# A change to a kernel

A Trainium2 kernel in raw Bass. Each change is traced through the code before it is run; then its result is given, and at the end why.

## The inputs

From the reference program:

~~~python
D_MODEL = 1024
BATCH = 1
SEQ = 256
DEPTH = 2
D_FF = 2816
MLA_HEADS = 4
MLA_Q_LORA = 384
MLA_KV_LORA = 256
MLA_NOPE = 128
MLA_ROPE = 64
MLA_V = 128
MLA_W = MLA_HEADS * MLA_V
MLSTM_HEADS = 4
MLSTM_DH = 128
MLSTM_W = MLSTM_HEADS * MLSTM_DH
MLSTM_CONV = 4
RET_HEADS = 4
RET_DH = 128
RET_W = RET_HEADS * RET_DH
N_BRANCH = 3
Q_BLOCK = 128
CHUNK = 128
ROPE_THETA = 10000.0
NORM_EPS = 1e-5
NEG_INF = -1e30
DN_ALPHA = (2 * DEPTH) ** 0.25
DN_BETA = (8 * DEPTH) ** -0.25
IN_SPLITS = (MLA_Q_LORA, MLA_KV_LORA, MLA_ROPE,
             MLSTM_W, MLSTM_W, MLSTM_W,
             MLSTM_HEADS, MLSTM_HEADS, MLSTM_W,
             RET_W, RET_W, RET_W, RET_W,
             N_BRANCH * D_MODEL)
IN_COLS = sum(IN_SPLITS)
kernel_name = 'hybrid_mla_mlstm_retention_macaron_deepnorm'
~~~

The reference program's inputs, by name, type and shape:

~~~text
x: float32 [1, 256, 1024]
positions: int32 [1, 256]
ffn1_w_gate: float32 [2, 1024, 2816]
ffn1_w_up: float32 [2, 1024, 2816]
ffn1_w_down: float32 [2, 2816, 1024]
ln1_g: float32 [2, 1024]
ln1_b: float32 [2, 1024]
w_in: float32 [2, 1024, 7880]
mla_q_norm_g: float32 [2, 384]
mla_w_uq: float32 [2, 384, 768]
mla_kv_norm_g: float32 [2, 256]
mla_w_ukv: float32 [2, 256, 1024]
mlstm_conv_w: float32 [2, 4, 1024]
mlstm_conv_b: float32 [2, 1024]
mlstm_gate_b: float32 [2, 8]
mlstm_norm_g: float32 [2, 512]
ret_norm_g: float32 [2, 512]
w_br_mla: float32 [2, 512, 1024]
w_br_mlstm: float32 [2, 512, 1024]
w_br_ret: float32 [2, 512, 1024]
gate_b: float32 [2, 3, 1024]
w_out: float32 [2, 1024, 1024]
ln2_g: float32 [2, 1024]
ln2_b: float32 [2, 1024]
ffn2_w_gate: float32 [2, 1024, 2816]
ffn2_w_up: float32 [2, 1024, 2816]
ffn2_w_down: float32 [2, 2816, 1024]
ln3_g: float32 [2, 1024]
ln3_b: float32 [2, 1024]
~~~

## The kernel

This version passes the check below. Parts that the changes do not touch are left out, as marked.

~~~python
from contextlib import ExitStack
import concourse.bass as bass
import numpy as np
from concourse import mybir
F32 = mybir.dt.float32
F32R = mybir.dt.float32r
I32 = mybir.dt.int32
ALU = mybir.AluOpType
ACT = mybir.ActivationFunctionType
AX = mybir.AxisListType
P = 128
DEPTH, SEQ, D_MODEL, D_FF = 2, 256, 1024, 2816
TT = SEQ // P
KC = D_MODEL // P
HEADS, DH = 4, 128
ROPE = 64
# ... lines 17 to 21 left out
MLA_SCALE = (DH + ROPE) ** -0.5
# ... lines 23 to 47 left out
CONST_SIZES = dict(ident=P, ones=P, mask=384, pmask=384, decay=HEADS * 384, sel=HEADS * P,
# ... lines 49 to 60 left out
def constants():
# ... lines 62 to 65 left out
    c[:, at["ones"]:at["ones"] + P] = 1.0
# ... lines 67 to 79 left out
    for n, half in enumerate((DH // 2, ROPE // 2)):
# ... lines 81 to 86 left out
def build(nc, a):
# ... lines 88 to 104 left out
    cos_r, sin_r, cos_m, sin_m = (tables[:, n, :] for n in range(4))
# ... lines 106 to 111 left out
    xf = sb("xf", [P, KC, SEQ])
    r_rows, r_y, r_b, r_qk, r_rq, r_rk = (region(n) for n in (3072, 24576, 15360, 8192, 4096, 4096))
    r_u2, r_mv = region(22656), region(4 * TT * HEADS * (DH + 1))
    stats = sb("stats", [P, TT, 2, 6])
    mv = sb("mv", [P, TT, 2])
    std = sb("std", [P, TT])
    rstd = sb("rstd", [P, TT])
    shift = sb("shift", [P, TT])
# ... lines 120 to 122 left out
    a_col = sb("a_col", [P, 2, TT, HEADS])
# ... lines 124 to 129 left out
    z = place("z", [P, TT, D_MODEL], F32, r_u2)
# ... lines 131 to 136 left out
    rv = place("rv", [P, TT, HEADS * DH], F32, r_u2)
    rg = place("rg", [P, HEADS, TT, DH], F32, r_u2 + 4096)
    rot = place("rot", [P, 2 * SEQ], F32, r_u2 + 8320)
# ... lines 140 to 151 left out
    hq = place("hq", [P, 2, 2, TT], F32, r_rows + 576)
# ... lines 153 to 164 left out
    q_nope = place("q_nope", [P, HEADS, SEQ], F32, r_b + 1024)
    k_nope = place("k_nope", [P, HEADS, SEQ], F32, r_b + 7168)
    v_mla = place("v_mla", [P, TT, HEADS * DH], F32, r_b + 11264)
    hn = place("hn", [P, 4, 2 * SEQ], F32, r_b)
    mo = place("mo", [P, HEADS, TT, DH], F32, r_b + 8192)
# ... lines 170 to 172 left out
    ml_v = place("ml_v", [P, TT, HEADS, DH + 1], F32, r_mv)
# ... lines 174 to 181 left out
    ps = ctx.enter_context(nc.psum_tensor("ps", [P, 8, 512], F32))
# ... lines 183 to 188 left out
    ident, ones = C("ident"), C("ones")
    square_loaded, const_loaded = sem("square_loaded"), sem("const_loaded")
    x_loaded, out_stored = [sem(f"x_loaded{t}") for t in range(TT)], sem("out_stored")
    w_loaded = [sem(f"w_loaded{s}") for s in range(RING)]
    c2_loaded = sem("c2_loaded")
    w_hi, w_lo, w_used = sem("w_hi"), sem("w_lo"), sem("w_used")
# ... lines 195 to 212 left out
    lat_std, lat_rstd, lat_scaled = sem("lat_std"), sem("lat_rstd"), sem("lat_scaled")
    lat_hi, lat_lo = sem("lat_hi"), sem("lat_lo")
    rot_copied, rot_parts, rotated = sem("rot_copied"), sem("rot_parts"), sem("rotated")
    conv_pad, conv_copied, conv_tap, qk_silu = sem("conv_pad"), sem("conv_copied"), sem("conv_tap"), sem("qk_silu")
    q_copied, k_copied, v_copied = sem("q_copied"), sem("k_copied"), sem("v_copied")
# ... lines 218 to 234 left out
    def done_no(n):
        return n + 1
# ... lines 237 to 246 left out
    def unit(ring, n, lo=0, size=None):
        if ring is whi:
# ... lines 249 to 259 left out
    for n in range(1, N_UNITS):
        assert n % RING == 0 or shift_of(n - 1) <= shift_of(n)
    def nth_ffn(l, w):
        return 2 * l + w
    def step_no(l, w, j):
        return nth_ffn(l, w) * NF + j + 1
    def gate_no(l, w, j):
        return nth_ffn(l, w) * (NF - 1) + j
    def up_no(l, w, j):
        return nth_ffn(l, w) * (NF - 2) + j
    def tile_no(stage, t):
        return stage * TT + t + 1
    def half_no(stage, t, half):
        return (stage * TT + t) * 2 + half + 1
    MIX_SIZE = ([2048] * 4 + [KC * C2] + [2048] * 4 + [QC * 384] * 2 + [VC * 1024]
                + [2048] * (MIX_FIXED - 12 + MIX_LOOP + MIX_OUT))
    def size_of(n):
        k = n % U_LAYER - MIX_BASE
        return MIX_SIZE[k] if 0 <= k < U_MIX else UNIT
    def flat(ap):
        return ap.rearrange("p a b -> p (a b)")
    def halves(ap):
        return ap.rearrange("p (a b) -> p a b", a=2)
    def twice(table):
        return table.unsqueeze(1).broadcast_to([P, 2, SEQ])
    PROJ = ["c0", "c1", "c2", "qk0", "qk1", "qk2", "qk3", "qn0", "qr", "qn1", "kn0", "kn1", "v0", "v1",
# ... lines 286 to 291 stand in the diff
    GATE_BANK, BRANCH_BANK = (4, 5), (6, 7)
    FFN_GATE, FFN_UP, TILE_BANK = 6, 4, (6, 4)
    block = ctx.enter_context(nc.Block())
    @block.sync
    def _(sp):
        for s, n in ((gates_ready, 1), (branch_added, 1)):
            sp.sem_inc(s, n)
        def load_x(t):
            sp.dma_start(z[:, t, :], a["x"][0, t * P:(t + 1) * P, :]).then_inc(x_loaded[t], 16)
        load_x(0)
        def load(n, src, shape):
            if n >= RING:
                sp.wait_ge(w_used, done_no(freed_by(n)))
            sp.dma_start(unit(raw, n).rearrange("p (a b) -> p a b", a=shape[0]), src)\
              .then_inc(w_loaded[n % RING], 16)
        def chunks(src):
            return src.rearrange("(k p) n -> p k n", p=P)
        def load_in(l, m, lo, n):
            load(l * U_LAYER + MIX_BASE + m, chunks(a["w_in"][l, :, lo:lo + n]), (KC, n))
        def load_half(l, m, lo, half):
            rows = slice(half * D_MODEL // 2, (half + 1) * D_MODEL // 2)
            load(l * U_LAYER + MIX_BASE + m, chunks(a["w_in"][l, rows, lo:lo + 512]), (KC // 2, 512))
        def ffn(l, w):
            base = l * U_LAYER + FFN_BASE[w]
            wg, wu, wd = (a[f"ffn{w + 1}_w_{n}"] for n in ("gate", "up", "down"))
            def cols(src, f):
# ... lines 318 to 320 left out
            if l == w == 0:
                for n, src in enumerate((cols(wg, 0), cols(wu, 0))):
                    dst = unit(raw, n).rearrange("p (a b) -> p a b", a=KC)
                    sp.dma_start(dst[:, 0:KC // 2, :], src[:, 0:KC // 2, :]).then_inc(half_loaded[n], 16)
                    sp.dma_start(dst[:, KC // 2:, :], src[:, KC // 2:, :]).then_inc(w_loaded[n], 16)
# ... lines 326 to 335 left out
        def mixer(l):
# ... lines 337 to 343 left out
            dst = unit(raw, n).rearrange("p (a b) -> p a b", a=KC)
            for c0, lo, width in ((0, 512, 192), (192, C_GATES, 32), (C2 - HEADS, C_GATES + HEADS, HEADS)):
                sp.dma_start(dst[:, :, c0:c0 + width], chunks(a["w_in"][l, :, lo:lo + width]))\
# ... lines 347 to 370 left out
        for i, dst in enumerate((g_row, b_row)):
            sp.dma_start(dst[:, :], a["ln_rows"][DEPTH - 1, 2, i, :].partition_broadcast(P)).then_inc(rows_loaded, 16)
        for half in range(2 * TT):
# ... lines 374 to 376 left out
        sp.wait_ge(out_stored, 2 * TT * 16)
    @block.gpsimd
    def _(pool):
# ... lines 380 to 386 left out
        for n in range(4):
# ... lines 388 to 390 left out
            pool.tensor_scalar(ang[:, :], pos_f[:, :], C("invf", 1, n // 2), None, ALU.mult).then_inc(angle_step, 1)
            pool.wait_ge(angle_step, s0 + 1)
            pool.tensor_scalar(turns[:, :], ang[:, :], 1 / TWO_PI, quarter, ALU.mult, ALU.add).then_inc(angle_step, 1)
# ... lines 394 to 397 left out
            for i, part in enumerate((PI_A, PI_B, PI_C)):
                pool.wait_ge(angle_step, s0 + 4 + 2 * i)
                pool.tensor_scalar(whole[:, :], turns[:, :], part, None, ALU.mult).then_inc(angle_step, 1)
# ... lines 401 to 407 left out
        for n in (1, 3):
            pool.tensor_scalar(tables[:, n, :], tables[:, n, :], C("sign", 1, n // 2), None,
                               ALU.mult).then_inc(sign_ready, 1)
    @block.scalar
    def _(act):
        def hi(n):
            if n % U_LAYER == MIX_BASE + 4:
                act.wait_ge(c2_loaded, (n // U_LAYER + 1) * 48)
            else:
                act.wait_ge(w_loaded[n % RING], load_no(n) * 16)
            act.activation(unit(whi, n), unit(raw, n), ACT.Copy).then_inc(w_hi, 1)
        def ffn(l, w):
# ... lines 420 to 427 left out
            def gate_of(j):
# ... lines 429 to 431 left out
                act.activation(halves(gsum[:, :]), ps[:, FFN_GATE:FFN_GATE + 2, SEQ:], ACT.Copy).then_inc(gate_part, 1)
# ... lines 433 to 439 left out
            def up_of(j):
                act.wait_ge(w_used, done_no(base + 3 * j))
                act.activation(halves(usum[:, :]), ps[:, FFN_UP:FFN_UP + 2, SEQ:], ACT.Copy).then_inc(up_part, 1)
            if nth:
                hi(base + 2)
            tile_silu(0)
            hi(base + 3)
            tile_silu(1)
            hi(base + 4)
            for j in range(1, NF):
                hi(base + 3 * j + 2)
                gate_of(j)
                silu_of(j)
                if base + 3 * j + 3 < N_UNITS:
                    hi(base + 3 * j + 3)
                if j < NF - 1:
                    up_of(j)
                if base + 3 * j + 4 < N_UNITS:
                    hi(base + 3 * j + 4)
        def scale_x(stage, t):
            act.wait_ge(rows_turned, half_no(stage, t, 1))
            tok = slice(t * P, (t + 1) * P)
            for k in range(4, KC):
                src = ps[:, 5, (k - 4) * P:(k - 3) * P]
                if stage == 0:
                    last = act.activation(xf[:, k, tok], src, ACT.Copy)
                else:
                    l, w = (stage - 1) // 3, (stage - 1) % 3
                    last = act.activation(xf[:, k, tok], src, ACT.Identity, bias=par_col(l, "ln_b", 8 * w + k),
                                          scale=par_col(l, "ln_g", 8 * w + k))
            last.then_inc(x_upper, 1)
        def layer_norm(l, w):
            turn = l * 3 + w
            act.activation(warm[:, :], C("eps", 1), ACT.Sqrt)
            for t in range(TT):
                act.wait_ge(ln_var, tile_no(turn, t))
                act.activation(std[:, t:t + 1], mv[:, t, 1:2], ACT.Sqrt,
                               bias=C("eps", 1, 1)).then_inc(ln_std, 1)
                if turn == 3 * DEPTH - 1:
                    continue
                act.wait_ge(ln_shift, tile_no(turn, t))
                act.activation(z[:, t, 512:], ps[:, 2 * t + 1, :], ACT.Identity, bias=shift[:, t:t + 1],
                               scale=rstd[:, t:t + 1]).then_inc(rows_up, 1)
                scale_x(turn + 1, t)
        def mixer(l):
            m0 = l * U_LAYER + MIX_BASE
# ... lines 486 to 492 stand in the diff
                return last
            def exps(h):
                act.wait_ge(s_negmax, l * 4 + (h + 1))
                for q, (c0, c1) in enumerate(((0, P), (P, 3 * P))):
                    last = act.activation(sc[:, h % 2, c0:c1], sc[:, h % 2, c0:c1], ACT.Exp,
                                          bias=mx[:, h, q:q + 1], accum_out=rowsum[:, h, q:q + 1])
                last.then_inc(s_exp, 1)
            def pt_copy(h):
                act.wait_ge(p_turned, l * 4 + (h + 1))
                copy(pt[:, h % 2, :], f"T{h}", 0, 384).then_inc(p_copied, 1)
            def bc_copy(p):
                act.wait_ge(bc_done, l * 2 + (p + 1))
                copy(flat(bc[:, 2 * p:2 * p + 2, :]), f"bc{p}").then_inc(bc_copied, 1)
            def decay(h):
                act.wait_ge(decay_arg, l * 4 + (h + 1))
                act.activation(sc[:, h % 2, :], sc[:, h % 2, :], ACT.Exp, scale=-1.0).then_inc(decay_ready, 1)
            def gates(dst, t, job, func):
                return act.activation(dst[:, :, t, :], ps[:, BANK[job], :].rearrange("p (h d) -> p h d", h=HEADS), func)
            def head_std(g):
                act.wait_ge(h_var, l * 4 + (2 * g + 2))
                act.activation(hsd[:, 2 * g:2 * g + 2, :], hmv[:, 2 * g:2 * g + 2, :, 1], ACT.Sqrt,
                               bias=C("eps", 1)).then_inc(h_std, 1)
            hi(m0 + 2)
            hi(m0 + 3)
            if l == 0:
                act.wait_ge(sign_ready, 2)
                act.activation(tables[:, :, :], tables[:, :, :], ACT.Sin).then_inc(sin_ready, 1)
            hi(m0 + 4)
            hi(m0 + 5)
            act.wait_ge(w_used, done_no(m0 + 2))
            copy(flat(lat[:, 0:2, :]), "c0").then_inc(lat_copied, 1)
            hi(m0 + 6)
            act.wait_ge(w_used, done_no(m0 + 3))
            copy(flat(lat[:, 2:4, :]), "c1").then_inc(lat_copied, 1)
            hi(m0 + 7)
            act.wait_ge(w_used, done_no(m0 + 4))
            copy(lat[:, 4, :], "c2", 0, SEQ).then_inc(lat_copied, 1)
            for p0 in (0, ROPE):
                copy(rot[p0:p0 + ROPE, 0:SEQ], "c2", SEQ, SEQ, src=slice(0, ROPE))
            for i in range(4):
                p0, p1 = 32 * i, 32 * (1 - i % 2)
                last = copy(rot_sw[p0:p0 + 32, 0:SEQ], "c2", SEQ, SEQ, src=slice(p1, p1 + 32))
            last.then_inc(rot_copied, 1)
            act.activation(row_i[:, :], ps[ROPE:ROPE + HEADS, BANK["c2"], SEQ:], ACT.Identity,
                           bias=par_col(l, "i_b", 0)[ROPE:ROPE + HEADS, :])
            act.activation(row_f[:, :], ps[96:96 + HEADS, BANK["c2"], SEQ:], ACT.Identity,
                           bias=par_col(l, "f_b", 0)[96:96 + HEADS, :]).then_inc(f_pre, 1)
            hi(m0 + 8)
            act.wait_ge(lat_summed, l + 1)
            act.activation(lat_rs[:, 0:SEQ], ps[:, BANK["rms"], 0:SEQ], ACT.Sqrt, scale=1.0 / Q_LORA, bias=C("eps", 1))
            act.activation(lat_rs[:, SEQ:], ps[:, BANK["rms"], SEQ:], ACT.Sqrt, scale=1.0 / KV_LORA,
                           bias=C("eps", 1)).then_inc(lat_std, 1)
            for i in range(4):
                act.wait_ge(w_used, done_no(m0 + 5 + i))
                act.activation(conv_in[:, 2 * i:2 * i + 2, CONV - 1:PADW], halves(ps[:, BANK[f"qk{i}"], :]),
                               ACT.Copy).then_inc(conv_copied, 1)
                hi(m0 + 9 + i)
# ... lines 550 to 562 stand in the diff
            exps(0)
            exps(1)
            hi(m0 + 15)
            act.wait_ge(f_abs, l + 1)
            act.activation(row_t[:, :], row_t[:, :], ACT.Exp, scale=-1.0).then_inc(f_exp, 1)
            act.wait_ge(f_exp, l + 1)
            act.activation(row_t[:, :], row_t[:, :], ACT.Ln, bias=C("one")[0:HEADS, :]).then_inc(f_log, 1)
            pt_copy(0)
            pt_copy(1)
            act.wait_ge(conv_tap, l * 32 + 32)
            act.activation(ml_qk[:, 4:8, :], ml_qk[:, 4:8, :], ACT.Silu).then_inc(qk_silu, 1)
            hi(m0 + 16)
            act.wait_ge(gm_row_ready, l + 1)
            act.activation(row_m[:, SEQ:], row_t[:, :], ACT.Exp, scale=-1.0).then_inc(floor_ready, 1)
            act.wait_ge(w_used, done_no(m0 + 12))
            act.wait_ge(rotated, l * 6 + 2)
            swap("rq0", 64).then_inc(rot_copied, 1)
            exps(2)
            exps(3)
            hi(m0 + 17)
            act.wait_ge(w_used, done_no(m0 + 13))
            act.wait_ge(rotated, l * 6 + 3)
            swap("rq1", 64).then_inc(rot_copied, 1)
            act.wait_ge(mla_done, l * 2 + 1)
            pt_copy(2)
            pt_copy(3)
            hi(m0 + 18)
            bc_copy(0)
            act.wait_ge(w_used, done_no(m0 + 14))
            act.wait_ge(rotated, l * 6 + 4)
            swap("rk0", 64).then_inc(rot_copied, 1)
            decay(0)
            decay(1)
            hi(m0 + 19)
            act.wait_ge(w_used, done_no(m0 + 15))
            act.wait_ge(rotated, l * 6 + 5)
            swap("rk1", 64).then_inc(rot_copied, 1)
            hi(m0 + 20)
            bc_copy(1)
            hi(m0 + 21)
            decay(2)
            decay(3)
            hi(m0 + 22)
            hi(m0 + 23)
            act.wait_ge(w_used, done_no(m0 + 19))
            for t in range(TT):
                gates(mo, t, f"mo{t}", ACT.Sigmoid).then_inc(mo_ready, 1)
            head_std(0)
            hi(m0 + 24)
            hi(m0 + 25)
            act.wait_ge(w_used, done_no(m0 + 21))
            for t in range(TT):
                gates(rg, t, f"rg{t}", ACT.Silu).then_inc(rg_ready, 1)
            head_std(1)
            for b in range(3):
                turn = l * 3 + b
                for h in range(2):
                    for i in range(3):
                        hi(m0 + 26 + 6 * b + 3 * h + i)
# ... lines 622 to 631 left out
            hi(m0 + 44)
            hi(m0 + 45)
# ... lines 634 to 644 left out
        hi(2)
# ... lines 646 to 655 left out
    def _(dve):
# ... lines 657 to 659 left out
        def ffn(l, w):
            base = l * U_LAYER + FFN_BASE[w]
            nth = nth_ffn(l, w)
            def tile_product(t):
# ... lines 664 to 669 left out
                dve.scalar_tensor_tensor(out=hid[:, part], in0=ps[:, TILE_BANK[t] + 1, 0:SEQ], scalar=0.5 / ALPHA,
                                         in1=silu[:, part], op0=ALU.mult, op1=ALU.mult).then_inc(tok_hid, 1)
# ... lines 672 to 676 left out
            def gate_sum(j):
                dve.wait_ge(gate_part, gate_no(l, w, j))
                dve.tensor_tensor(halves(gsum[:, :]), ps[:, FFN_GATE:FFN_GATE + 2, 0:SEQ], halves(gsum[:, :]), ALU.add)\
                   .then_inc(gate_summed, 1)
            def product(j):
                if j < NF - 1:
                    dve.wait_ge(up_part, up_no(l, w, j))
                    dve.tensor_tensor(halves(usum[:, :]), ps[:, FFN_UP:FFN_UP + 2, 0:SEQ], halves(usum[:, :]), ALU.add)\
# ... lines 685 to 692 left out
                dve.scalar_tensor_tensor(out=hid[:, :], in0=up, scalar=0.5 / ALPHA, in1=silu[:, :],
                                         op0=ALU.mult, op1=ALU.mult).then_inc(prod_done, 1)
# ... lines 695 to 720 left out
        def split_x(stage, t, half):
            part, tok = slice(4 * half, 4 * half + 4), slice(t * P, (t + 1) * P)
            dve.tensor_copy(xhi[:, part, tok], xf[:, part, tok]).then_inc(x_hi, 1)
            dve.wait_ge(x_hi, half_no(stage, t, half))
            dve.tensor_tensor(xlo[:, part, tok], xf[:, part, tok], xhi[:, part, tok].bitcast(F32),
                              ALU.subtract).then_inc(x_ready, 1)
        def scale_x(stage, t):
            dve.wait_ge(rows_turned, half_no(stage, t, 0))
            tok = slice(t * P, (t + 1) * P)
            if stage == 0:
                last = dve.tensor_copy(xf[:, 0:4, tok], ps[:, 4, :].rearrange("p (k n) -> p k n", k=4))
            else:
                l, w = (stage - 1) // 3, (stage - 1) % 3
                for k in range(4):
                    last = dve.tensor_scalar(xf[:, k, tok], ps[:, 4, k * P:(k + 1) * P], par_col(l, "ln_g", 8 * w + k),
                                             par_col(l, "ln_b", 8 * w + k), ALU.mult, ALU.add)
# ... lines 737 to 739 left out
        def layer_norm(l, w):
# ... lines 741 to 748 left out
            def aggregate(t):
                dve.wait_ge(ln_stats, turn * 4 + (2 * t + 2))
                dve.bn_aggr(mv[:, t, :], flat(stats[:, t, :, :])).then_inc(ln_var, 1)
# ... lines 752 to 755 left out
            def store_rows(t):
                dve.wait_ge(rows_loaded, 32)
                dve.wait_ge(ln_var, tile_no(turn, t))
                for c in range(2):
# ... lines 760 to 762 left out
                    dve.scalar_tensor_tensor(out=z[:, t, part], in0=ps[:, 2 * t + c, :], scalar=mv[:, t, 0:1],
                                             in1=g_row[:, part], op0=ALU.subtract, op1=ALU.mult).then_inc(rows_scaled, 1)
                for c in range(2):
                    part = slice(512 * c, 512 * c + 512)
                    dve.wait_ge(rows_scaled, 2 * t + c + 1)
                    dve.scalar_tensor_tensor(out=z[:, t, part], in0=z[:, t, part], scalar=rstd[:, t:t + 1],
                                             in1=b_row[:, part], op0=ALU.mult, op1=ALU.add).then_inc(out_ready, 1)
            def normalise(t):
                dve.scalar_tensor_tensor(out=shift[:, t:t + 1], in0=mv[:, t, 0:1], scalar=-1.0, in1=rstd[:, t:t + 1],
                                         op0=ALU.mult, op1=ALU.mult).then_inc(ln_shift, 1)
                dve.tensor_scalar(z[:, t, 0:512], ps[:, 2 * t, :], mv[:, t, 0:1], rstd[:, t:t + 1],
                                  ALU.subtract, ALU.mult).then_inc(rows_lo, 1)
# ... lines 775 to 777 left out
            if last_turn:
                store_rows(0)
                measure(2)
                measure(3)
                aggregate(1)
                store_rows(1)
                return
            invert(0)
            normalise(0)
            scale_x(turn + 1, 0)
            measure(2)
            dve.wait_ge(x_upper, tile_no(turn + 1, 0))
            split_x(turn + 1, 0, 1)
            measure(3)
            aggregate(1)
            invert(1)
            normalise(1)
            scale_x(turn + 1, 1)
            dve.wait_ge(x_upper, tile_no(turn + 1, 1))
            split_x(turn + 1, 1, 1)
        def mixer(l):
            m0 = l * U_LAYER + MIX_BASE
            def stt(out, in0, scalar, op0, in1, op1):
                return dve.scalar_tensor_tensor(out=out, in0=in0, scalar=scalar, in1=in1, op0=op0, op1=op1)
            def rotate(r, dst, cos, sin, n=2):
                def wide(x):
# ... lines 804 to 811 stand in the diff
                    for i in range(2):
                        r_h = slice(ROPE * i, ROPE * i + ROPE)
                        last = dve.tensor_tensor(q_rope[r_h, i::2, :], wide(rot)[r_h], wide(rot_sw)[r_h], ALU.add)
                    last.then_inc(rotated, 1)
                else:
                    dve.tensor_tensor(dst, wide(rot), wide(rot_sw), ALU.add).then_inc(rotated, 1)
            def conv(i):
                dve.wait_ge(conv_copied, l * 4 + (i + 1))
                dve.wait_ge(conv_pad, l + 1)
                for n, tap in enumerate(range(CONV - 1, -1, -1)):
                    for c, j in enumerate((2 * i, 2 * i + 1)):
                        col = par_col(l, "conv_w", 8 * tap + j)
                        shifted = conv_in[:, j, tap:tap + SEQ]
                        if n == 0:
                            dve.tensor_scalar(ml_qk[:, j, :], shifted, col, par_col(l, "conv_b", j),
                                              ALU.mult, ALU.add).then_inc(conv_tap, 1)
                        else:
                            dve.wait_ge(conv_tap, l * 32 + (8 * i + 2 * (n - 1) + c + 1))
                            stt(ml_qk[:, j, :], shifted, col, ALU.mult, ml_qk[:, j, :], ALU.add).then_inc(conv_tap, 1)
            def scores(h):
                dve.wait_ge(s_done, l * 4 + (h + 1))
                if h >= 2:
                    dve.wait_ge(p_turned, l * 4 + (h - 1))
                stt(sc[:, h % 2, :], ps[:, BANK[f"S{h}"], 0:384], MLA_SCALE, ALU.mult, C("mask"),
                    ALU.add).then_inc(s_masked, 1)
                dve.wait_ge(s_masked, l * 4 + (h + 1))
# ... lines 838 to 841 left out
                dve.tensor_scalar(mx[:, h, :], mx[:, h, :], -1.0, None, ALU.mult).then_inc(s_negmax, 1)
            def probs(h):
# ... lines 844 to 846 left out
                for q, (c0, c1) in enumerate(((0, P), (P, 3 * P))):
                    last = dve.tensor_scalar(sc[:, h % 2, c0:c1], sc[:, h % 2, c0:c1], rinv[:, h, q:q + 1],
                                             None, ALU.mult)
                last.then_inc(s_probs, 1)
            def split_y(n, src):
                hi_p, lo_p = (flat(t[:, n // 2, 2 * (n % 2):2 * (n % 2) + 2, :]) for t in (yhi, ylo))
# ... lines 853 to 869 left out
            def weigh(h):
                dve.wait_ge(ml_scored, l * 4 + (h + 1))
                dve.wait_ge(decay_ready, l * 4 + (h + 1))
                stt(sc[:, h % 2, :], ps[:, BANK[f"mS{h}"], 0:384], HEAD_SCALE, ALU.mult, sc[:, h % 2, :],
                    ALU.mult).then_inc(ml_probs, 1)
            def ml_scale(n):
                for i in range(2):
                    den = ps[:, BANK[f"mpv{2 * n + i}"], DH::SEQ]
                    dve.wait_ge(ml_summed, l * 4 + (2 * n + i + 1))
                    stt(hq[:, n, i, :], den, -1.0, ALU.mult, a_col[:, 1, :, 2 * n + i], ALU.max).then_inc(den_step, 1)
# ... lines 880 to 886 left out
                for i in range(2):
                    num = halves(ps[:, BANK[f"mpv{2 * n + i}"], :])[:, :, 0:DH]
                    dve.tensor_tensor(halves(hn[:, n, i * SEQ:(i + 1) * SEQ]), num,
                                      hq[:, n, i, :].unsqueeze(2).broadcast_to([P, TT, DH]), ALU.mult)\
# ... lines 891 to 907 left out
            def head_norm(n):
                dve.wait_ge(h_rstd, l * 2 + (n // 2 + 1))
                for k in range(4):
                    last = dve.tensor_scalar(hn[:, n, k * DH:(k + 1) * DH], head_rows(n, k), hmv[:, n, k, 0:1],
                                             hsd[:, n, k:k + 1], ALU.subtract, ALU.mult)
# ... lines 913 to 916 left out
                dve.tensor_tensor(hn[:, n, :], hn[:, n, :], gates, ALU.mult).then_inc(h_ready, 1)
            def gain_out(n):
                dve.wait_ge(h_turned, l * 4 + (n + 1))
                for i in range(2):
                    hd = 2 * (n % 2) + i
                    src, g = ps[:, BANK[f"hT{n}"], i * SEQ:(i + 1) * SEQ], par_col(l, "ml_g" if n < 2 else "rt_g", hd)
                    last = dve.tensor_scalar(yhi[:, 1 + n // 2, hd, :], src, g, None, ALU.mult)
                last.then_inc(y_hi, 1)
                dve.wait_ge(y_hi, l * 6 + (n + 3))
                for i in range(2):
                    hd = 2 * (n % 2) + i
                    src, g = ps[:, BANK[f"hT{n}"], i * SEQ:(i + 1) * SEQ], par_col(l, "ml_g" if n < 2 else "rt_g", hd)
                    last = stt(ylo[:, 1 + n // 2, hd, :], src, g, ALU.mult, yhi[:, 1 + n // 2, hd, :].bitcast(F32),
                               ALU.subtract)
                last.then_inc(y_lo, 1)
            def ret_probs(h):
# ... lines 933 to 935 left out
                stt(pt[:, h % 2, :], ps[:, BANK[f"rS{h}"], 0:384], HEAD_SCALE, ALU.mult,
                    C("decay", 384, 384 * h), ALU.mult).then_inc(rt_probs, 1)
            dve.memset(conv_in[:, :, 0:CONV - 1], 0.0).then_inc(conv_pad, 1)
            for i in range(2):
                dve.memset(q_rope[ROPE * i:ROPE * i + ROPE, 1 - i::2, :], 0.0)
# ... lines 941 to 945 left out
            for t in range(TT):
                dve.tensor_copy(ml_v[:, t, :, 0:DH], ps[:, BANK[f"mv{t}"], :].rearrange("p (h d) -> p h d", h=HEADS))\
                   .then_inc(v_copied, 1)
            lo(m0 + 5)
            for i in range(3):
                part = slice(2 * i, min(2 * i + 2, QC + VC))
                dve.wait_ge(lat_copied, l * 3 + (i + 1))
                dve.tensor_tensor(lat_sq[:, part, :], lat[:, part, :], lat[:, part, :],
                                  ALU.mult).then_inc(lat_squared, 1)
                dve.wait_ge(lat_squared, l * 3 + (i + 1))
                c, more = ((0, 1), (0, 2), (3, 4))[i]
                dve.tensor_tensor(lat_sq[:, c, :], lat_sq[:, c, :], lat_sq[:, more, :], ALU.add).then_inc(lat_added, 1)
                if i < 2:
                    lo(m0 + 6 + i)
            rotate(0, k_rope[:, :], cos_m, sin_m, 1)
            lo(m0 + 8)
            dve.wait_ge(lat_std, l + 1)
            dve.reciprocal(lat_rs[:, :], lat_rs[:, :]).then_inc(lat_rstd, 1)
            dve.wait_ge(lat_rstd, l + 1)
            for c in range(QC + VC):
                g = par_col(l, "q_g", c) if c < QC else par_col(l, "kv_g", c - QC)
                last = stt(lat[:, c, :], lat[:, c, :], g, ALU.mult,
                           lat_rs[:, 0:SEQ] if c < QC else lat_rs[:, SEQ:], ALU.mult)
            last.then_inc(lat_scaled, 1)
            dve.wait_ge(lat_scaled, l + 1)
            dve.tensor_copy(lhi[:, :, :], lat[:, :, :]).then_inc(lat_hi, 1)
            dve.wait_ge(lat_hi, l + 1)
            dve.tensor_tensor(llo[:, :, :], lat[:, :, :], lhi[:, :, :].bitcast(F32), ALU.subtract).then_inc(lat_lo, 1)
            conv(0)
            lo(m0 + 9)
            conv(1)
# ... lines 977 to 984 stand in the diff
                dve.tensor_copy(v_mla[:, t, :], ps[:, BANK[f"v{t}"], :]).then_inc(v_copied, 1)
            scores(0)
            scores(1)
            dve.wait_ge(f_pre, l + 1)
            stt(row_t[:, :], row_f[:, :], -1.0, ALU.mult, row_f[:, :], ALU.max).then_inc(f_abs, 1)
            probs(0)
            probs(1)
            lo(m0 + 14)
            conv(3)
            lo(m0 + 15)
            dve.wait_ge(f_log, l + 1)
            dve.memset(row_m[:, SEQ:], 0.0)
            stt(row_f[:, :], row_f[:, :], 0.0, ALU.min, row_t[:, :], ALU.subtract).then_inc(log_f, 1)
            dve.wait_ge(log_f, l + 1)
            dve.tensor_tensor_scan(row_t[:, :], row_f[:, :], row_m[:, SEQ:], 0.0, ALU.add,
                                   ALU.add).then_inc(g_row_ready, 1)
            dve.wait_ge(g_row_ready, l + 1)
            dve.tensor_tensor(row_i[:, :], row_i[:, :], row_t[:, :], ALU.subtract).then_inc(a_row_ready, 1)
            dve.wait_ge(a_row_ready, l + 1)
            dve.tensor_tensor_scan(row_m[:, 0:SEQ], row_i[:, :], row_i[:, :], 0.0, ALU.max,
                                   ALU.max).then_inc(m_row_ready, 1)
            dve.wait_ge(m_row_ready, l + 1)
            dve.tensor_tensor(row_t[:, :], row_t[:, :], row_m[:, 0:SEQ], ALU.add).then_inc(gm_row_ready, 1)
            y_mla(0)
            scores(2)
# ... lines 1010 to 1012 left out
            rotate(2, rq[:, 0:2, :], cos_r, sin_r)
# ... lines 1014 to 1016 left out
            dve.tensor_copy(a_col[:, :, :, :].rearrange("p c t h -> p (c t h)"),
                            ps[:, BANK["aT"], 0:2 * TT * HEADS]).then_inc(a_copied, 1)
            rotate(3, rq[:, 2:4, :], cos_r, sin_r)
# ... lines 1020 to 1025 left out
            rotate(4, rk[:, 0:2, :], cos_r, sin_r)
            lo(m0 + 19)
            ml_scale(0)
            rotate(5, rk[:, 2:4, :], cos_r, sin_r)
# ... lines 1030 to 1036 left out
            for t in range(TT):
                dve.tensor_copy(rv[:, t, :], ps[:, BANK[f"rv{t}"], :]).then_inc(v_copied, 1)
# ... lines 1039 to 1054 left out
            for b in range(3):
                turn = l * 3 + b
                for h in range(2):
# ... lines 1058 to 1068 left out
                    for c in range(2):
                        part = gate[:, 2 * c:2 * c + 2, :]
                        dst = merged[:, 4 * h + 2 * c:4 * h + 2 * c + 2, :]
                        if b == 0:
                            stt(dst, halves(ps[:, BRANCH_BANK[c], :]), 1.0 / ALPHA, ALU.mult, part, ALU.mult)\
                                .then_inc(branch_added, 1)
                        else:
                            stt(part, halves(ps[:, BRANCH_BANK[c], :]), 1.0 / ALPHA, ALU.mult, part, ALU.mult)\
                                .then_inc(gate_used, 1)
                    for c in range(2):
                        if b:
                            dst = merged[:, 4 * h + 2 * c:4 * h + 2 * c + 2, :]
                            dve.wait_ge(gate_used, l * 8 + (4 * b + 2 * h + c - 3))
                            dve.wait_ge(branch_added, turn * 4 + (2 * h + c - 2))
                            dve.tensor_tensor(dst, dst, gate[:, 2 * c:2 * c + 2, :], ALU.add).then_inc(branch_added, 1)
# ... lines 1084 to 1123 left out
    def _(pe):
# ... lines 1125 to 1149 left out
        def seed(t, half):
            for k in range(4 * half, 4 * half + 4):
                pe.matmul(ps[:, 2 * t + half, (k % 4) * P:(k % 4 + 1) * P], xf[:, k, t * P:(t + 1) * P],
# ... lines 1153 to 1162 left out
        def two_chunks(bank, n, width=256, n_k=KC, xh=x_h, xl=x_l):
# ... lines 1164 to 1222 left out
        def ffn(l, w):
# ... lines 1224 to 1250 left out
            def tile_up(t):
                out, halves_k = ps[:, TILE_BANK[t] + 1, 0:SEQ], (range(0, KC // 2), range(KC // 2, KC))
                wh, wl = slot(base + 1, FB)
                for x in (xhi, xlo):
                    for half, kks in enumerate(halves_k):
# ... lines 1256 to 1259 left out
                        tile_pass(out, wh, x, t, kks, 0, start=x is xhi and half == 0)
# ... lines 1261 to 1275 left out
            for j in range(1, NF):
# ... lines 1277 to 1284 left out
                if j == 1:
                    pe.wait_ge(tok_hid, tile_no(nth, 1))
                    for c in range(2):
                        for t in range(TT):
# ... lines 1289 to 1313 left out
        def mixer(l):
            m0 = l * U_LAYER + MIX_BASE
            stage = l * 3 + 1
            def project(m, job):
                pe.wait_ge(w_lo, done_no(m0 + m))
                two_chunks(BANK[job], m0 + m).then_inc(w_used, 1)
            def values_half(m, jobs, half):
                pe.wait_ge(w_lo, done_no(m0 + m))
                for t, job in enumerate(jobs):
                    for kk in range(KC // 2):
                        last = tile_columns(ps[:, BANK[job], :], m0 + m, kk, half * KC // 2 + kk, t,
# ... lines 1325 to 1328 left out
            def mla_scores(h):
                out = ps[:, BANK[f"S{h}"], :]
                for q, (lo_c, hi_c, n) in enumerate(((0, P, P), (P, 3 * P, SEQ))):
                    tok = slice(q * P, (q + 1) * P)
                    pe.matmul(out[:, lo_c:hi_c], q_nope[:, h, tok], k_nope[:, h, 0:n], start=True, stop=False)
# ... lines 1334 to 1354 left out
            def ret_values(p):
                for i in range(2):
                    pe.wait_ge(rt_probs, l * 4 + (2 * p + i + 1))
                    outs = [ps[:, BANK[f"rpv{p}"], (2 * i + t) * DH:(2 * i + t + 1) * DH] for t in range(TT)]
                    cols = slice((2 * p + i) * DH, (2 * p + i + 1) * DH)
                    last = token_values(outs, pt[:, i, :], [rv[:, t, cols] for t in range(TT)])
                last.then_inc(rt_summed, 1)
            def key_scores(job, q, k, h):
                out = ps[:, BANK[job], :]
# ... lines 1364 to 1369 left out
            def ml_values(h):
                outs = [ps[:, BANK[f"mpv{h}"], t * SEQ:t * SEQ + DH + 1] for t in range(TT)]
                pe.wait_ge(ml_probs, l * 4 + (h + 1))
                token_values(outs, sc[:, h % 2, :], [ml_v[:, t, h, :] for t in range(TT)]).then_inc(ml_summed, 1)
            def spread(p):
                pe.wait_ge(zeros_ready, 1)
                for i in range(2):
                    last = pe.matmul(ps[:, BANK[f"bc{p}"], i * SEQ:(i + 1) * SEQ], C("sel", P, (2 * p + i) * P),
                                     rows_all[:, 0:SEQ], start=True, stop=True)
                last.then_inc(bc_done, 1)
            def head_turn(n):
                pe.wait_ge(h_ready, l * 4 + (n + 1))
                for k in range(4):
                    last = pe.transpose(ps[:, BANK[f"hT{n}"], k * P:(k + 1) * P], hn[:, n, k * DH:(k + 1) * DH], ident)
                last.then_inc(h_turned, 1)
            def first_values(t, half):
                out, kks, first = ps[:, BANK[f"mv{t}"], :], range(4 * half, 4 * half + 4), 4 * half
                wh, wl = slot(m0 + half, 512)
                pe.wait_ge(w_lo, done_no(m0 + half))
                pe.wait_ge(x_hi, half_no(stage, t, half))
                tile_pass(out, wh, xhi, t, kks, first, start=half == 0)
                if t == 0 and half == 1:
                    turn_rows(stage, 1)
                pe.wait_ge(x_ready, half_no(stage, t, half))
                tile_pass(out, wh, xlo, t, kks, first)
                return tile_pass(out, wl, xhi, t, kks, first, stop=half == 1)
            first_values(0, 0)
# ... lines 1397 to 1402 stand in the diff
            pe.wait_ge(v_copied, l * 6 + 1)
            features(ps[:, BANK["c2"], 0:SEQ], m0 + 4, C2, slice(0, P), x_h, x_l, KC)
            last = features(ps[0:C2 - P, BANK["c2"], SEQ:], m0 + 4, C2, slice(P, C2), x_h, x_l, KC)
            last.then_inc(w_used, 1)
            pe.wait_ge(v_copied, l * 6 + 2)
            project(5, "qk0")
            pe.wait_ge(lat_added, l * 3 + 3)
            pe.matmul(ps[:, BANK["rms"], 0:SEQ], ones, lat_sq[:, 0, :], start=True, stop=True)
            pe.matmul(ps[:, BANK["rms"], SEQ:], ones, lat_sq[:, QC, :], start=True, stop=True).then_inc(lat_summed, 1)
            pe.wait_ge(lat_copied, l * 3 + 1)
            project(6, "qk1")
            pe.wait_ge(lat_copied, l * 3 + 2)
            project(7, "qk2")
            pe.wait_ge(f_pre, l + 1)
            project(8, "qk3")
            pe.wait_ge(lat_lo, l + 1)
            q_h, q_l = latent(0)
            for i in range(2):
                k = m0 + 9 + i
                pe.wait_ge(w_lo, done_no(k))
                if i == 0:
                    pe.wait_ge(conv_copied, l * 4 + 2)
                else:
                    pe.wait_ge(conv_copied, l * 4 + 3)
                two_chunks(BANK[f"qn{i}"], k, 384, QC, q_h, q_l)
                features(ps[:, BANK["qr"], i * SEQ:(i + 1) * SEQ], k, 384, slice(2 * P, 3 * P), q_h, q_l, QC)\
                    .then_inc(w_used, 1)
            k = m0 + 11
            k_h, k_l = latent(QC)
            pe.wait_ge(w_lo, done_no(k))
            for i in range(2):
                if i == 0:
                    pe.wait_ge(conv_copied, l * 4 + 4)
                else:
                    pe.wait_ge(q_copied, l * 2 + 1)
                for c in range(2):
                    last = features(ps[:, BANK[f"kn{i}"], c * SEQ:(c + 1) * SEQ], k, 1024,
# ... lines 1440 to 1450 stand in the diff
                                 wv[0][:, kk, :, P:256], wv[1][:, kk, :, P:256], kk == 0, kk == VC - 1)
            last.then_inc(w_used, 1)
            pe.wait_ge(rotated, l * 6 + 2)
            pe.wait_ge(k_copied, l * 2 + 1)
# ... lines 1455 to 1462 stand in the diff
            pe.wait_ge(s_masked, l * 4 + 1)
            mla_values(0)
            pe.wait_ge(s_masked, l * 4 + 2)
# ... lines 1466 to 1472 stand in the diff
            pe.wait_ge(p_copied, l * 4 + 2)
            pe.wait_ge(floor_ready, l + 1)
            for c, rows in enumerate((row_i, row_m[:, SEQ:])):
                for t in range(TT):
                    pos = (c * TT + t) * HEADS
                    last = pe.matmul(ps[:, BANK["aT"], pos:pos + HEADS], rows[:, t * P:(t + 1) * P],
                                     ident[0:HEADS, 0:HEADS], start=True, stop=True)
            last.then_inc(a_turned, 1)
            pe.wait_ge(s_masked, l * 4 + 3)
# ... lines 1482 to 1488 stand in the diff
            mla_values(1)
            pe.wait_ge(qk_silu, l * 2 + 2)
            pe.wait_ge(p_copied, l * 4 + 4)
            ml_scores(0)
            ml_scores(1)
            pe.wait_ge(rot_copied, l * 6 + 4)
            values_half(16, ("rv0", "rv1"), 0)
            pe.wait_ge(ones_set, l + 1)
            pe.wait_ge(bc_copied, l * 2 + 1)
            ml_values(0)
            pe.wait_ge(y_lo, l * 6 + 2)
            ml_values(1)
            spread(1)
            values_half(17, ("rv0", "rv1"), 1)
            ml_scores(2)
            pe.wait_ge(bc_copied, l * 2 + 2)
            ml_scores(3)
            pe.wait_ge(rot_copied, l * 6 + 6)
            values_half(18, ("mo0", "mo1"), 0)
            pe.wait_ge(h_scaled, l * 4 + 1)
            ml_values(2)
            pe.wait_ge(h_scaled, l * 4 + 2)
            ml_values(3)
            pe.wait_ge(rotated, l * 6 + 6)
            ret_scores(0)
            ret_scores(1)
            values_half(19, ("mo0", "mo1"), 1)
            pe.wait_ge(h_scaled, l * 4 + 3)
            pe.wait_ge(v_copied, l * 6 + 6)
            ret_values(0)
            ret_scores(2)
            ret_scores(3)
            values_half(20, ("rg0", "rg1"), 0)
            pe.wait_ge(h_scaled, l * 4 + 4)
            ret_values(1)
            values_half(21, ("rg0", "rg1"), 1)
            for b in range(3):
                turn = l * 3 + b
                for h in range(2):
                    for i in range(2):
                        k = m0 + 22 + 6 * b + 3 * h + i
                        pe.wait_ge(w_lo, done_no(k))
# ... lines 1531 to 1536 stand in the diff
                            head_turn(2 * h + 1)
                    k = m0 + 24 + 6 * b + 3 * h
                    pe.wait_ge(w_lo, done_no(k))
                    if h and b:
                        pe.wait_ge(gate_used, l * 8 + (4 * b - 2))
                    elif h:
                        pe.wait_ge(branch_added, turn * 4 + 3)
                        pe.matmul(ps[:, BRANCH_BANK[0], 0:SEQ], ones, xf[:, 0, :], start=True, stop=True)
                    else:
                        pe.wait_ge(branch_added, turn * 4 + 1)
                        pe.wait_ge(rg_ready, l * 2 + 2)
                        pe.wait_ge(y_lo, l * 6 + (2 * b + 2))
                    for c in range(4):
                        last = features(ps[:, BRANCH_BANK[c // 2], (c % 2) * SEQ:(c % 2 + 1) * SEQ], k, 512,
                                        slice(c * P, (c + 1) * P), lambda kk: yhi[:, b, kk, :],
                                        lambda kk: ylo[:, b, kk, :], HEADS)
                    last.then_inc(w_used, 1)
            def merged_chunks(i):
                def pick(kk, t):
                    return mhi[:, 2 * i + kk, t * P:(t + 1) * P], mlo[:, 2 * i + kk, t * P:(t + 1) * P]
                return pick
            for i in range(MIX_OUT):
                k = m0 + 40 + i
                pe.wait_ge(w_lo, done_no(k))
                pe.wait_ge(m_lo, l * 4 + (i + 1))
                if i == 0:
                    for t in range(TT):
# ... lines 1564 to 1579 left out
def lay_out(inputs):
# ... lines 1581 to 1584 left out
    uq = np.asarray(inputs["mla_w_uq"]).reshape(DEPTH, Q_LORA, 2, 2, DH + ROPE)
    a["mla_w_uq"] = np.concatenate([uq[..., :DH].reshape(DEPTH, Q_LORA, 2, 2 * DH),
                                    uq[..., DH:].reshape(DEPTH, Q_LORA, 2, 2 * ROPE)], axis=3)\
# ... lines 1588 to 1597 left out
    parts = dict(
# ... lines 1599 to 1605 left out
        i_b=rows_as_column(gate_b[:, :HEADS], ROPE), f_b=rows_as_column(gate_b[:, HEADS:], 96))
# ... lines 1607 to 1621 left out
~~~

## The check

Each version is built for the chip and then run in the instruction-level simulator with its race detector on. The run must end, and the outputs must be finite and agree with the reference within bounds. A version can fail by a data race, a semaphore race, a deadlock, NaN or inf, wrong values, a read of memory that it has not written, or a refusal by the build. The simulator fills memory that was never written with NaN and refuses most reads of bytes that still belong to an earlier tile. The race detector takes semaphore waits and drains, with what follows from them, as order. Queue order serves between TensorE's matmuls and transposes, except in the row-tile case below; on another engine it does not order a compute instruction's write after an earlier compute instruction's read, whatever the distance. It also counts as data races, when nothing orders them, two engines on one PSUM bank and 32-partition quadrant, reads included; two matmuls from different row tiles of one tiling mode into one bank and quadrant; and two Pool instructions in which different Q7 cores both read or both write the same 16 partitions, the cores being counted from each operand's start partition. A wait on an engine's compute instruction covers its earlier compute instructions. Most reads of SBUF or PSUM bytes last written under another tensor's name are refused, padding included.

## Change 1, to the kernel above

~~~diff
--- before.py
+++ after.py
@@ -286,6 +286,7 @@
             "rq0", "rq1", "rk0", "rk1", "rv0", "rv1", "mo0", "mo1", "rg0", "rg1"]
     SMALL = ["rms", "S0", "S1", "T0", "T1", "pv0", "S2", "S3", "pv1", "T2", "T3", "bc0"]
     BANK = {n: 4 + i % 4 for i, n in enumerate(PROJ)} | {n: i % 4 for i, n in enumerate(SMALL)}
+    BANK |= {"v0": 3, "v1": 0}
     BANK |= {"mv0": 6, "mv1": 7, "aT": 0, "mS0": 1, "mS1": 2, "mpv0": 3, "mpv1": 0, "bc1": 1, "mS2": 2, "mS3": 1,
              "mpv2": 3, "mpv3": 0, "rS0": 2, "rS1": 1, "rpv0": 3, "rS2": 2, "rS3": 1, "rpv1": 0,
              "hT0": 2, "hT1": 1, "hT2": 3, "hT3": 0}
@@ -486,7 +487,8 @@
             def copy(dst, job, lo=0, n=512, func=ACT.Copy, src=slice(0, P)):
                 return act.activation(dst, ps[src, BANK[job], lo:lo + n], func)
             def swap(job, half):
-                copy(rot[:, :], job)
+                if half == ROPE:
+                    copy(rot[:, :], job)
                 for p0 in range(0, P, half):
                     p1 = p0 ^ half
                     last = copy(rot_sw[p0:p0 + half, :], job, src=slice(p1, p1 + half))
@@ -550,13 +552,13 @@
             act.wait_ge(w_used, done_no(m0 + 9))
             copy(flat(q_nope[:, 0:2, :]), "qn0").then_inc(q_copied, 1)
             act.wait_ge(w_used, done_no(m0 + 10))
-            copy(flat(q_nope[:, 2:4, :]), "qn1").then_inc(q_copied, 1)
             act.wait_ge(rotated, l * 6 + 1)
             swap("qr", 32).then_inc(rot_copied, 1)
-            hi(m0 + 13)
+            copy(flat(q_nope[:, 2:4, :]), "qn1").then_inc(q_copied, 1)
             act.wait_ge(k_done, l + 1)
             copy(flat(k_nope[:, 0:2, :]), "kn0").then_inc(k_copied, 1)
             copy(flat(k_nope[:, 2:4, :]), "kn1").then_inc(k_copied, 1)
+            hi(m0 + 13)
             hi(m0 + 14)
             act.wait_ge(conv_tap, l * 32 + 16)
             act.activation(ml_qk[:, 0:4, :], ml_qk[:, 0:4, :], ACT.Silu).then_inc(qk_silu, 1)
@@ -804,8 +806,13 @@
                     return halves(x[:, :]) if n == 2 else x[:, 0:SEQ]
                 factors = [twice(t) if n == 2 else t for t in (cos, sin)]
                 dve.wait_ge(sin_ready, 1)
-                dve.wait_ge(rot_copied, l * 6 + (r + 1))
-                dve.tensor_tensor(wide(rot), wide(rot), factors[0], ALU.mult)
+                if dst is None:
+                    dve.wait_ge(w_used, done_no(m0 + 10))
+                    dve.tensor_tensor(wide(rot), halves(ps[:, BANK["qr"], :]), factors[0], ALU.mult)
+                    dve.wait_ge(rot_copied, l * 6 + (r + 1))
+                else:
+                    dve.wait_ge(rot_copied, l * 6 + (r + 1))
+                    dve.tensor_tensor(wide(rot), wide(rot), factors[0], ALU.mult)
                 dve.tensor_tensor(wide(rot_sw), wide(rot_sw), factors[1], ALU.mult).then_inc(rot_parts, 1)
                 dve.wait_ge(rot_parts, l * 6 + (r + 1))
                 if dst is None:
@@ -977,8 +984,8 @@
             lo(m0 + 10)
             lo(m0 + 11)
             conv(2)
+            rotate(1, None, cos_m, sin_m)
             lo(m0 + 12)
-            rotate(1, None, cos_m, sin_m)
             lo(m0 + 13)
             dve.wait_ge(w_used, done_no(m0 + 11))
             for t in range(TT):
@@ -1397,6 +1404,7 @@
             first_values(0, 1)
             first_values(1, 0).then_inc(w_used, 1)
             first_values(1, 1).then_inc(w_used, 1)
+            pe.matmul(ps[:, BANK["rms"], 0:SEQ], ones, xf[:, 0, :], start=True, stop=True)
             project(2, "c0")
             project(3, "c1")
             pe.wait_ge(w_lo, done_no(m0 + 4))
@@ -1440,11 +1448,8 @@
                                     slice(256 * (2 * i + c), 256 * (2 * i + c) + P), k_h, k_l, VC)
             last.then_inc(k_done, 1)
             wv = [t.rearrange("p k (h n) -> p k h n", n=256) for t in slot(k, 1024)]
-            for t in (1, 0):
-                if t == 0:
-                    pe.wait_ge(rot_copied, l * 6 + 2)
-                else:
-                    pe.wait_ge(q_copied, l * 2 + 2)
+            pe.wait_ge(lat_std, l + 1)
+            for t in range(TT):
                 tok = slice(t * P, (t + 1) * P)
                 for kk in range(VC):
                     last = tile3(ps[:, BANK[f"v{t}"], :], lhi[:, QC + kk, tok], llo[:, QC + kk, tok],
@@ -1455,8 +1460,8 @@
             mla_scores(0)
             mla_scores(1)
             project(12, "rq0")
+            pe.wait_ge(v_copied, l * 6 + 4)
             mla_turn(0)
-            pe.wait_ge(lat_std, l + 1)
             mla_turn(1)
             pe.wait_ge(k_copied, l * 2 + 2)
             project(13, "rq1")
@@ -1466,7 +1471,7 @@
             mla_scores(2)
             pe.wait_ge(p_copied, l * 4 + 1)
             mla_scores(3)
-            pe.wait_ge(v_copied, l * 6 + 3)
+            pe.wait_ge(rot_copied, l * 6 + 2)
             project(14, "rk0")
             pe.wait_ge(y_lo, l * 6 + 1)
             mla_turn(2)
@@ -1482,7 +1487,7 @@
             mla_turn(3)
             pe.wait_ge(s_masked, l * 4 + 4)
             spread(0)
-            pe.wait_ge(v_copied, l * 6 + 4)
+            pe.wait_ge(q_copied, l * 2 + 2)
             project(15, "rk1")
             pe.wait_ge(a_copied, l + 1)
             pe.wait_ge(p_copied, l * 4 + 3)
@@ -1531,6 +1536,8 @@
                         pe.wait_ge(gates_ready, turn * 4 + (2 + i if h else 1))
                         if b == h == 0:
                             pe.wait_ge(mo_ready, l * 2 + i + 1)
+                            if i == 0:
+                                pe.matmul(ps[:, BANK["rS2"], 0:SEQ], ones, xf[:, 0, :], start=True, stop=True)
                         two_chunks(GATE_BANK[i], k).then_inc(w_used, 1)
                         if b == 0 and i == 1:
                             head_turn(2 * h)
~~~

### Trace

1. Hunks in order.
 - BANK: "v0" goes from bank 4 to 3, "v1" from 5 to 0.
 - `swap`: the copy into `rot` happens only for `half == ROPE` (64).
 - ACT mixer: the "qn1" copy moves after `swap("qr", 32)`; `hi(m0 + 13)` moves after the two kn copies.
 - `rotate`: for `dst is None`, DVE multiplies straight from PSUM "qr" after a wait on `w_used`, and waits on `rot_copied` only afterwards.
 - DVE: `rotate(1, ...)` moves ahead of `lo(m0 + 12)`.
 - PE: a filler matmul into "rms" (bank 0) after the first values.
 - PE values: the per-t waits go, one `lat_std` wait comes, order 0 then 1.
 - PE: `v_copied, l * 6 + 4` now precedes `mla_turn(0)`, and `lat_std` leaves that place.
 - PE: "rk0" waits on `rot_copied, l * 6 + 2`, "rk1" on `q_copied, l * 2 + 2`.
 - PE: a filler matmul into "rS2" (bank 2).

2. Bank table. By `4 + i % 4` over PROJ: c0 4, c1 5, c2 6, qk0 7, qk1 4, qk2 5, qk3 6, qn0 7, qr 4, qn1 5, kn0 6, kn1 7, then rq0 6, rq1 7, rk0 4, rk1 5. SMALL gives rms 0, S0 1, S1 2, T0 3, T1 0. So v0 shares bank 3 with T0, and v1 shares bank 0 with rms and T1.

3. Does v1 overwrite rms before ACT has read it? ACT's two Sqrt reads of bank 0 end in `.then_inc(lat_std, 1)`, and PE now has `pe.wait_ge(lat_std, l + 1)` before the values. Earlier contents of banks 0 and 3 were layer-norm rows. Their last readers are DVE's `normalise` and ACT's `rows_up` activation. Both come before the last `split_x`: DVE's own order and the `x_upper` wait precede the `x_hi` increment that `first_values(1, 1)` waits on. Both banks are free.

4. Does T0 or T1 overwrite v0 or v1 too soon? `v_copied` takes 2 increments from ml_v, then 2 from v_mla, so `l * 6 + 4` means both value copies are done. It precedes `mla_turn(0)` and `mla_turn(1)`. This closes, and the old bank 4 and 5 waits on `v_copied` have no remaining purpose.

5. Banks 4 and 5 without the values: rk0 follows qr, rk1 follows qn1. PE's `rot_copied, l * 6 + 2` covers ACT's `swap("qr")`. The earlier `pe.wait_ge(rotated, l * 6 + 2)` covers DVE's new PSUM read. For rk1, `q_copied, l * 2 + 2` is the qn1 copy. PE's writes are ordered after all readers.

6. Can the moved instructions deadlock? `project(12)` needs `lo(m0 + 12)`, which follows `rotate(1)`. That needs `rot_copied` 2, from a swap that waits on `w_used` for m0+10 and `rotated` l*6+1, both earlier. `hi(m0 + 13)` follows a wait on `k_done`, which PE increments after kn1. That needs `q_copied` 1, given before the swap. DVE's `lo(m0 + 13)` then precedes the v copies, which PE awaits at `mla_turn(0)`. The body of `lo` is left out, but its name and counters fit a wait on `w_hi`. No cycle is visible.

7. The filler into bank 0 reads `ones` and `xf[:, 0, :]`. `scale_x` on DVE wrote chunk 0 for both token tiles before the x_hi that `first_values(1, 1)` awaited. The operands are fp32 like the rms matmul. The real rms matmul later starts afresh, behind it on PE's queue. Nothing reads the filler.

8. The filler into bank 2: the last reader of "rS2" is DVE's `ret_probs(2)`, awaited by `ret_values(1)` through `rt_probs, l * 4 + 3` and `+ 4`. `head_turn(0)` writes hT0 later on PE. This is harmless.

9. The new DVE operand: `halves(ps[:, BANK["qr"], :])` is [128, 2, 256], as are `wide(rot)` and `twice(t)`. There is one PSUM input, which is legal for VectorE. `swap("qr", 32)` no longer writes `rot`, so the result is numerically the same. `swap("rq0", 64)` still copies.

10. DVE now writes `rot` before the `rot_copied` wait. Could this overtake its own read of `rot` in `rotate(0)`? After rotate(0) DVE executes `dve.wait_ge(lat_rstd, l + 1)` on a later DVE compute instruction, and a wait on an engine's compute instruction covers its earlier compute instructions. ACT's writes to `rot` from "c2" lie behind rotate(0)'s `rot_copied` wait. The buffer is ordered.

11. Who else reads bank 4 while DVE reads it? ACT:
 `act.wait_ge(w_used, done_no(m0 + 10))`, `act.wait_ge(rotated, l * 6 + 1)`, `swap("qr", 32)`
 with four copies `ps[src, 4, 0:512]` for partitions 32..63, 0..31, 96..127, 64..95. DVE:
 `dve.wait_ge(w_used, done_no(m0 + 10))`, then the multiply from `ps[:, 4, :]`, all four quadrants, then `dve.wait_ge(rot_copied, l * 6 + (r + 1))`.
 Both streams are released by the same PE increment.

12. Is there an order either way, taking l = 0? For ACT after DVE, ACT would need a signal from DVE's multiply. Its waits are `w_used` and `rotated` >= 1, and 1 comes from rotate(0), several DVE blocks earlier. For DVE after ACT, DVE needs a semaphore given by the swap or later ACT work. `rot_copied` >= 2 is that semaphore, but stands one line after the PSUM read. Before it, `conv(2)` waits for `conv_copied` 3, and `lo(m0 + 11)` concerns a unit whose `hi` ran in the conv loop; both precede the swap on ACT. Moving `hi(m0 + 13)` and `lo(m0 + 12)` adds nothing. So neither order exists, for l = 0 or l = 1.

13. Does read against read matter? The Trainium skill's PSUM page says two engines on the same bank and quadrant at once raise `PSUM_COLLISION`, a ScalarE read with a VectorE read included, and colliding reads may return wrong data. The check also counts reads. The previous code had ACT alone reading "qr", with DVE working from the SBUF copy.

14. Weighing: the value banks, filler matmuls, moved waits and `rot` reuse all close. The unordered pair of reads on bank 4 does not, and it needs no particular schedule to be unordered. The forecast is a data race, as a PSUM bank conflict between ACT's `swap("qr", 32)` and DVE's first multiply in `rotate(1, ...)`.

Verdict before the run: it fails with a data race (chance of passing: 5 in 100).

### Result

The version failed with a data race.

~~~text
PsumBankConflict: PSUM bank conflict (core 0): DVE READ(ps) and the earlier Activation READ(ps) both use PSUM bank 4, partitions 0-31, and nothing orders them: the earlier instruction is Activation instruction #122 and engine DVE is only synchronized with Activation instructions through #117.
Prior Instruction I-931 : ACT Activation out=[dt.float32@rot_sw_80_set+16384:[[512, 32], [1, 512]]] in=[dt.float32@ps_set+2048:[[4096, 32], [1, 512]], 0, 1, 0] func=ActivationFunctionType.Copy 
Current Instruction I-2282 : DVE TensorTensor wait:S[w_used]>=44 out=[dt.float32@rot_79_set:[[512, 128], [1, 512]]] in=[dt.float32@ps_set+2048:[[4096, 128], [1, 512]], dt.float32@tables_51_set+512:[[1024, 128], [0, 2], [1, 256]]] op=AluOpType.mult 
~~~

## Trying a fix

Step 12 found it. Activation #122, I-931, is a "qr" copy inside `swap("qr", 32)`; I-2282 is DVE's multiply, released by `w_used` >= 44. DVE is synchronized only through Activation #117, because `rot_copied` is awaited after the bank 4 read. That wait must precede it.

~~~diff
--- before.py
+++ after.py
@@ -809,6 +809,6 @@
                 if dst is None:
                     dve.wait_ge(w_used, done_no(m0 + 10))
+                    dve.wait_ge(rot_copied, l * 6 + (r + 1))
                     dve.tensor_tensor(wide(rot), halves(ps[:, BANK["qr"], :]), factors[0], ALU.mult)
-                    dve.wait_ge(rot_copied, l * 6 + (r + 1))
                 else:
                     dve.wait_ge(rot_copied, l * 6 + (r + 1))
~~~

The increment of `rot_copied` sits on the last of the four swap copies, so all of ACT's bank 4 reads precede DVE's. ACT's later copies use banks 5, 6 and 7, and `rotated` still holds back "rk0". The swap needs nothing from `rotate(1)`, so no cycle arises, and no count changes. The direct PSUM read remains. The risk left is a hidden fault in the moved value banks or in left-out lines. Chance of passing: 90 in 100.

The patched version passed the check.

The run confirms that awaiting `rot_copied` ahead of the bank 4 read closes the race; the patched version was not run on a chip. This cures the fault and keeps the direct PSUM read, but the multiply can no longer overlap the swap's reads. The forecast's "ACT's later copies use banks 5, 6 and 7" holds only up to "kn1": `pt_copy(0)` reads bank 3 and "rk0" bank 4. The try's "That wait must precede it" is too strict: `swap` could instead wait for an increment on the multiply.

## Why change 1 failed

The check decides the case: two engines' reads of one bank and quadrant need an order. Before the change ACT alone read "qr", and DVE multiplied the SBUF copy after `rot_copied`. On a chip the harm is real if the reads overlap: the Trainium skill's PSUM page measured ScalarE-read with VectorE-read collisions, with an error and mostly wrong data.

The trace in hindsight. Steps 11 and 12 decided it: the same `w_used` release on both sides, and `rot_copied` one line after the PSUM read. Step 6 rests on the left-out body of `lo`, step 3 partly on left-out layer-norm lines, and step 8 on where the left-out code calls `ret_probs`. The patched version keeps the bank moves, both filler matmuls and the PSUM operand, and passed the check with them. It writes `rot` after the `rot_copied` wait, so it does not test step 10, which argues for a write ahead of that wait. The trace named no second fault, and the run showed none.

To carry over. When an engine is switched from an SBUF copy to reading PSUM itself, check that its read is ordered, one way or the other, against every access of the other engine to that bank and quadrant, and not only after the matmul that filled it.
